# A change to a kernel

A Trainium2 kernel in Tile. Each change is traced through the code before it is run; then its result is given, and at the end why.

## The inputs

From the reference program:

~~~python
D_MODEL = 1024
BATCH = 1
SEQ = 512
DEPTH = 2
CHUNK = 64
N_MIXERS = 2
N_SB_LAYERS = (DEPTH + 1) // 2
N_RG_LAYERS = DEPTH // 2
SB_HEADS = 16
SB_HEAD_DIM = D_MODEL // SB_HEADS
Q_BLOCK = 128
RG_WIDTH = D_MODEL
RG_BLOCKS = 16
RG_BLOCK_DIM = RG_WIDTH // RG_BLOCKS
RG_CONV = 4
RG_C = 8.0
D_FF = 4 * D_MODEL
EPS = 1e-6
kernel_name = 'hybrid_stickbreak_rglru_encoder'
_drawn_inputs = setup_inputs
def setup_inputs(seed: int = 0) -> dict:
    key = jax.random.key(seed)
    ks = jax.random.split(key, 20)
    f32 = jnp.float32
    res_scale = (2.0 * DEPTH) ** -0.5
    x = jax.random.normal(ks[0], (BATCH, SEQ, D_MODEL), f32)
    norm_mix = 1.0 + 0.02 * jax.random.normal(ks[1], (DEPTH, D_MODEL), f32)
    norm_mlp = 1.0 + 0.02 * jax.random.normal(ks[2], (DEPTH, D_MODEL), f32)
    mlp_w1 = jax.random.normal(ks[3], (DEPTH, D_MODEL, D_FF), f32) * D_MODEL ** -0.5
    mlp_w2 = jax.random.normal(ks[4], (DEPTH, D_FF, D_MODEL), f32) * (D_FF ** -0.5 * res_scale)
    sb_w_qkv = jax.random.normal(ks[5], (N_SB_LAYERS, D_MODEL, 3 * D_MODEL), f32) * D_MODEL ** -0.5
    sb_w_o = jax.random.normal(ks[6], (N_SB_LAYERS, D_MODEL, D_MODEL), f32) * (D_MODEL ** -0.5 * res_scale)
    rg_w_in = jax.random.normal(ks[7], (N_RG_LAYERS, D_MODEL, 2 * RG_WIDTH), f32) * D_MODEL ** -0.5
    rg_conv_w = jax.random.normal(ks[8], (N_RG_LAYERS, RG_CONV, RG_WIDTH), f32) * RG_CONV ** -0.5
    rg_conv_b = 0.01 * jax.random.normal(ks[9], (N_RG_LAYERS, RG_WIDTH), f32)
    rg_w_a = jax.random.normal(ks[10], (N_RG_LAYERS, RG_BLOCKS, RG_BLOCK_DIM, RG_BLOCK_DIM), f32) * RG_BLOCK_DIM ** -0.5
    rg_b_a = 0.01 * jax.random.normal(ks[11], (N_RG_LAYERS, RG_WIDTH), f32)
    rg_w_x = jax.random.normal(ks[12], (N_RG_LAYERS, RG_BLOCKS, RG_BLOCK_DIM, RG_BLOCK_DIM), f32) * RG_BLOCK_DIM ** -0.5
    rg_b_x = 0.01 * jax.random.normal(ks[13], (N_RG_LAYERS, RG_WIDTH), f32)
    u = jax.random.uniform(ks[14], (N_RG_LAYERS, RG_WIDTH), f32, 0.9, 0.999)
    s = u ** (1.0 / RG_C)
    rg_lambda = jnp.log(s) - jnp.log1p(-s)
    rg_w_o = jax.random.normal(ks[15], (N_RG_LAYERS, RG_WIDTH, D_MODEL), f32) * (RG_WIDTH ** -0.5 * res_scale)
    norm_final = 1.0 + 0.02 * jax.random.normal(ks[16], (D_MODEL,), f32)
    return {'x': x, 'norm_mix': norm_mix, 'norm_mlp': norm_mlp, 'mlp_w1': mlp_w1, 'mlp_w2': mlp_w2,
            'sb_w_qkv': sb_w_qkv, 'sb_w_o': sb_w_o, 'rg_w_in': rg_w_in, 'rg_conv_w': rg_conv_w,
            'rg_conv_b': rg_conv_b, 'rg_w_a': rg_w_a, 'rg_b_a': rg_b_a, 'rg_w_x': rg_w_x,
            'rg_b_x': rg_b_x, 'rg_lambda': rg_lambda, 'rg_w_o': rg_w_o, 'norm_final': norm_final}
def setup_inputs(seed=0):
    import zlib
    import numpy as np
    out = dict(_drawn_inputs(seed))
    spreads = {}
    factors = {'norm_mix': 4.687,
     'norm_mlp': 3.514,
     'rg_conv_b': 13.136,
     'rg_b_a': 64.0,
     'rg_b_x': 51.19,
     'norm_final': 8.1}
    for name, (base, spread) in spreads.items():
        noise = np.random.default_rng([zlib.crc32(name.encode()), seed]).standard_normal(out[name].shape)
        drawn = base * np.exp(spread * noise) if base else spread * noise
        out[name] = __import__('jax').numpy.asarray(drawn.astype(out[name].dtype))
    for name, factor in factors.items():
        out[name] = (out[name] * factor).astype(out[name].dtype)
    return out
~~~

## The kernel

This version passes the check below. Parts that the changes do not touch are left out, as marked.

~~~python
from contextlib import ExitStack, nullcontext
from itertools import chain, count, islice
import numpy as np
import concourse.bass as bass
import concourse.tile as tile
from concourse import mybir
from concourse.masks import make_identity
from concourse._compat import with_exitstack
F32 = mybir.dt.float32
F32R = mybir.dt.float32r
AF = mybir.ActivationFunctionType
ALU = mybir.AluOpType
PSUM = bass.MemoryType.PSUM
P = 128
S = 512
D = 1024
C = D // P
DFF = 4096
H = 16
HD = 64
EPS = 1e-6
# ... lines 22 to 37 stand in the diff
    ctx: ExitStack,
    tc: tile.TileContext,
    xT: bass.AP,
    cols: bass.AP,
    w_qk: bass.AP,
    w_v: bass.AP,
    w_so: bass.AP,
    w_in: bass.AP,
    w_gate: bass.AP,
    w_ro: bass.AP,
    w_m1: bass.AP,
    w_m2: bass.AP,
    w_last: bass.AP,
    g_final: bass.AP,
    out: bass.AP,
):
    nc = tc.nc
    V, A, G, PE = nc.vector, nc.scalar, nc.gpsimd, nc.tensor
    const = ctx.enter_context(tc.tile_pool(name="const", bufs=1))
    wpool = ctx.enter_context(tc.tile_pool(name="wpool", bufs=4))
    work = ctx.enter_context(tc.tile_pool(name="work", bufs=2))
    psum = ctx.enter_context(tc.tile_pool(name="psum", bufs=2, space=PSUM))
    TAGS = ("acc", "acc", "t", "t", "o", "o")
    turn = [0]
    def bank(tag=None):
        if tag is None:
            tag = TAGS[turn[0] % len(TAGS)]
            turn[0] += 1
        return psum.tile([P, S], F32, tag=tag, name=f"ps_{tag}")
    def f(ap):
        return ap.bitcast(F32)
    colt = const.tile([P, cols.shape[1]], F32, tag="colt", name="colt")
    def col(name):
        o, n = COLS[name]
        return colt[:, o : o + n]
    ones = const.tile([P, P], F32, tag="ones", name="ones")
    V.memset(ones, 1.0)
    ident = const.tile([P, P], F32, tag="ident", name="ident")
    make_identity(nc, ident)
    eps_t = const.tile([P, 1], F32, tag="eps", name="eps_t")
    V.memset(eps_t, EPS)
    A.activation(work.tile([P, 1], F32, tag="rt", name="early"), eps_t, AF.Sqrt)
    xgh = const.tile([P, C, S], F32R, tag="xgh", name="xgh")
    xgl = const.tile([P, C, S], F32R, tag="xgl", name="xgl")
    bh = const.tile([P, C, S], F32R, tag="bh", name="bh")
    bl = const.tile([P, C, S], F32R, tag="bl", name="bl")
    def halves(gname, c, xc):
        g = col(gname)[:, c : c + 1]
        A.activation(xgh[:, c, :], xc, AF.Identity, scale=g)
        V.scalar_tensor_tensor(xgl[:, c, :], xc, g, f(xgh[:, c, :]), ALU.mult, ALU.subtract)
    def inv_rms(ps):
        r = work.tile([P, S], F32, tag="r", name="r")
        A.activation(r, ps, AF.Sqrt, bias=eps_t, scale=1.0 / D)
        V.reciprocal(r, r)
        return r
    class Squares:
        def __init__(self):
            self.acc = work.tile([P, S], F32, tag="ssq", name="ssq", bufs=1)
        def chunk(self, c, xc):
            if c == 0:
                A.activation(self.acc, xc, AF.Square)
            else:
                sq = work.tile([P, S], F32, tag="sq", name="sq")
                A.activation(sq, xc, AF.Square)
                G.tensor_tensor(self.acc, self.acc, sq, ALU.add)
        def inv_rms(self):
            ps = bank("z")
            PE.matmul(ps, ones, self.acc, start=True, stop=True)
            return inv_rms(ps)
    def slab_parts(src, cuts):
# ... lines 108 to 116 stand in the diff
            V.tensor_tensor(wl[:, k, :], raw[:, k, :], f(wh[:, k, :]), ALU.subtract)
        return wh, wl, fetch, part
    wpools = [wpool]
    slabs = count()
    def slab(src, cut=1, ks=range(C)):
        raw = wpool.tile([P, C, P], F32, tag="raw", name="raw", bufs=3)
        k = slice(ks.start, ks.stop)
        nc.sync.dma_start(out=raw[:, k, :], in_=src[:, k, :])
        pool = wpools[next(slabs) % len(wpools)]
        wh = pool.tile([P, C, P], F32R, tag="wh", name="wh")
        wl = pool.tile([P, C, P], F32R, tag="wl", name="wl")
        for i in range(cut):
            k = slice(ks.start + i * len(ks) // cut, ks.start + (i + 1) * len(ks) // cut)
            A.copy(wh[:, k, :], raw[:, k, :])
            V.tensor_tensor(wl[:, k, :], raw[:, k, :], f(wh[:, k, :]), ALU.subtract)
        return wh, wl
    def three(ps, ah, al, wh, wl, start, stop):
        PE.matmul(ps, wh, ah, start=start, stop=False)
        PE.matmul(ps, wl, ah, start=False, stop=False)
        PE.matmul(ps, wh, al, start=False, stop=stop)
    def dense(src, ah, al, tag=None, halves=None, ks=range(C)):
        wh, wl = halves or slab(src, ks=ks)
        ps = bank(tag)
        for k in ks:
            three(ps, ah[:, k, :], al[:, k, :], wh[:, k, :], wl[:, k, :], k == ks[0], k == ks[-1])
        return ps
    NB = S // P
# ... lines 144 to 149 stand in the diff
        actx.enter_context(tc.manual_schedule(engines={mybir.EngineType.PE}))
        later = sp.tile([P, S], F32, tag="later", name="later")
        G.memset(later, 0.0)
        G.affine_select(
            later[:, S - P :], later[:, S - P :], pattern=[[-1, P]], compare_op=ALU.is_gt,
            fill=1.0, base=0, channel_multiplier=1,
        )
        scans = []
        for i in range(3):
            sc = sp.tile([P, S + 1], F32, tag=f"scan{i}", name=f"scan{i}")
            G.memset(sc[:, S : S + 1], 1.0)
            scans.append(sc)
        lasts = []
        for i in range(2):
            both = []
            for nm in ("h", "l"):
                t = sp.tile([P, 2 * P], F32R, tag=f"last{nm}{i}", name=f"last{nm}{i}")
                G.memset(f(t[:, :P]), 0.0)
                both.append(t)
# ... lines 169 to 180 stand in the diff
            xh = hp.tile([P, S], F32R, tag=f"{tag}h", name=f"{tag}h", bufs=1)
            xl = hp.tile([P, S], F32R, tag=f"{tag}l", name=f"{tag}l", bufs=1)
            A.copy(xh, x)
            V.tensor_tensor(xl, x, f(xh), ALU.subtract)
# ... lines 185 to 201 stand in the diff
                    then(pair, ps)
                yield
# ... lines 204 to 264 stand in the diff
                [t.rearrange("p (k two) f -> p k (two f)", two=2) for t in slab(w_v[m, i], CUT)]
                for i in range(2)
            ]
            for t in range(NB):
                ts = slice(t * P, (t + 1) * P)
                ps = bank(tags[t])[:, : 2 * P]
                for k in range(C):
                    wh, wl = (u[:, k % 4, :] for u in ws[k // 4])
                    PE.matmul(ps, xgh[:, k, ts], wh, start=k == 0, stop=False)
                    PE.matmul(ps, xgh[:, k, ts], wl, start=False, stop=False)
                    PE.matmul(ps, xgl[:, k, ts], wh, start=False, stop=k == C - 1)
                    if k == C - 1:
                        vt = hp.tile([P, 4, P], F32R, tag=f"v{t}", name=f"v{t}")
                        pv = ps.rearrange("p (h d) -> p h d", h=4)
                        rc = norm["rc"][:, t : t + 1]
                        A.activation(vt[:, :, :HD], pv, AF.Identity, scale=rc)
                        V.scalar_tensor_tensor(
                            vt[:, :, HD:], pv, rc, f(vt[:, :, :HD]), ALU.mult, ALU.subtract
                        )
                        v[m, t] = vt
                    if k % 2:
                        yield
        def so_part(c):
            wh, wl = slab(w_so[c], ks=range(EARLY))
            ps = bank("acc")
            for k in range(EARLY):
                three(ps, bh[:, k, :], bl[:, k, :], wh[:, k, :], wl[:, k, :], k == 0, k == EARLY - 1)
                if k == EARLY - 1:
                    early[c] = work.tile([P, S], F32, tag="early", name="early")
                    A.copy(early[c], ps)
                yield
        def so_steps(c, tag):
            wh, wl = slab(w_so[c], CUT)
            ps = bank(tag)
            so[c] = ps, wh, wl
            for k in range(C - 2):
                three(ps, bh[:, k, :], bl[:, k, :], wh[:, k, :], wl[:, k, :], k == 0, False)
                yield
        def so_more(c, k):
# ... lines 304 to 309 stand in the diff
                for qb in range(NB):
                    n = (qb + 1) * P
                    nn = max(n, 2 * P)
                    lhsT = q[pair][j][:, qb * P : n]
# ... lines 314 to 323 stand in the diff
                        fill=0.0, base=0, channel_multiplier=1,
                    )
                    sc = scans[turns[0] % 3]
                    turns[0] += 1
                    V.tensor_tensor_scan(
                        sc[:, S - n : S][:, ::-1], keep[:, :n][:, ::-1], later[:, S - n :][:, ::-1],
                        1.0, ALU.mult, ALU.max,
                    )
                    G.tensor_tensor(wt, wt, sc[:, S - n + 1 : S + 1], ALU.mult)
# ... lines 333 to 339 stand in the diff
                tr = bank("t")
                for qb in range(kb, NB):
                    PE.transpose(
                        tr[:, (qb - kb) * P : (qb - kb + 1) * P],
                        w[pair, j, qb][:, kb * P : (kb + 1) * P], ident,
                    )
                if kb < NB - 1:
                    th = hp.tile([P, S], F32R, tag="th", name="th", bufs=3)
                    tl = hp.tile([P, S], F32R, tag="tl", name="tl", bufs=3)
                    dh, dl, q0 = th[:, :n], tl[:, :n], kb * P
                    ready[j, kb] = dh, dl, q0
                else:
                    mh, ml = lasts[j]
                    dh, dl, q0 = mh[:, P:], ml[:, P:], (kb - 1) * P
                    ready[j, kb] = mh, ml, q0
                A.copy(dh, tr[:, :n])
                V.tensor_tensor(dl, tr[:, :n], f(dh), ALU.subtract)
            def times(j, kb):
                if kb == 0:
                    po[j] = bank("o")
                mh, ml, q0 = ready[j, kb]
                vt = v[pair // 2, kb][:, pair % 2 * 2 + j, :]
                PE.matmul(po[j][:, q0:], vt, mh, start=kb == 0, stop=False)
                PE.matmul(po[j][:, q0:], vt, ml, start=False, stop=kb == NB - 1)
                if kb == NB - 1:
                    tmp = hp.tile([HD, S], F32, tag="otmp", name="otmp", bufs=1)
                    A.copy(tmp, po[j][HD:, :])
                    V.tensor_tensor(o[half[j], :], po[j][:HD, :], tmp, ALU.add)
            order = [(j, kb) for j in range(2) for kb in range(NB)]
            for i, g in enumerate(order):
                turn(*g)
                yield
                if i > 1:
                    times(*order[i - 2])
                    yield
            for g in order[-2:]:
                times(*g)
                yield
            A.copy(bh[:, pair, :], o)
            G.tensor_tensor(bl[:, pair, :], o, f(bh[:, pair, :]), ALU.subtract)
# ... lines 380 to 385 stand in the diff
                values = v_steps(p // 2)
            fill += qk(p)
            if p == 1:
                fill += [(v_steps(0), 2 * C)]
            else:
                fill += [(islice(values, C), C)]
        fill += [(so_part(c), EARLY) for c in (4, 5)]
# ... lines 393 to 406 stand in the diff
            (start + i * span / n, x, i)
            for x, (gen, n, start, span) in enumerate(chains) for i in range(n)
# ... lines 409 to 416 stand in the diff
                done += 1
        for _, x, _ in due[done:]:
# ... lines 419 to 452 stand in the diff
            ps = dense(w_m1[layer, q4 * C + c], xgh, xgl)
            if r is None:
                r = sq.inv_rms()
            t = mp.tile([P, S], F32, tag="t", name="t", bufs=3)
            V.scalar_tensor_tensor(t, ps, 0.0, r, ALU.max, ALU.mult)
            A.activation(bh[:, c, :], t, AF.Square)
            u = mp.tile([P, S], F32, tag="u", name="u")
            G.tensor_tensor(u, t, t, ALU.mult)
            G.tensor_tensor(bl[:, c, :], u, f(bh[:, c, :]), ALU.subtract)
        return r
    wctx = ExitStack()
    wpools[:] = [wpool, wpool, wctx.enter_context(tc.tile_pool(name="wmore", bufs=2))]
    with tc.tile_pool(name="mlp0", bufs=2) as mp:
        r = None
        for q4 in range(NQ):
            r = up(mp, 0, q4, r, sq)
            if q4 < NQ - 1:
                for c in range(C):
                    add_x(c, dense(w_m2[0, q4 * C + c], bh, bl))
            else:
                sq = residual(w_m2[0, q4 * C : (q4 + 1) * C], "mix1")
    with ExitStack() as rctx:
        rp1 = rctx.enter_context(tc.tile_pool(name="rp1", bufs=1))
        rp2 = rctx.enter_context(tc.tile_pool(name="rp2", bufs=2))
        rctx.enter_context(tc.manual_schedule(engines={mybir.EngineType.PE}))
        lam = col("lam")
# ... lines 479 to 483 left out
        V.tensor_scalar(ab, lam, -1.0, None, ALU.mult)
        V.tensor_tensor(ab, ab, lam, ALU.max)
        A.activation(pp, ab, AF.Sigmoid, scale=-1.0)
        V.tensor_scalar(den, pp, -1.0, 2.0, ALU.mult, ALU.add)
        V.reciprocal(den, den)
        V.tensor_tensor(s1, pp, den, ALU.mult)
        V.tensor_tensor(s2, s1, s1, ALU.mult)
        V.tensor_scalar(pl, s2, 1.0 / 17, 1.0 / 15, ALU.mult, ALU.add)
        for n in (13, 11, 9, 7, 5, 3, 1):
            V.tensor_tensor(pl, pl, s2, ALU.mult)
            V.tensor_scalar(pl, pl, 1.0 / n, None, ALU.add)
        V.tensor_tensor(pl, pl, s1, ALU.mult)
        V.tensor_scalar(den, lam, -1.0, 0.0, ALU.mult, ALU.max)
        V.scalar_tensor_tensor(c8, pl, 2.0, den, ALU.mult, ALU.add)
        V.tensor_scalar(c4, c8, RG_C * 0.5, None, ALU.mult)
        V.tensor_scalar(c8, c8, -RG_C, None, ALU.mult)
        graws = []
        for i in range(2):
            t = rp1.tile([P, 2, P], F32, tag=f"graw{i}", name=f"graw{i}")
            G.memset(t, 0.0)
            graws.append(t)
        def gate_weights(c):
            raw = graws[c % 2]
            for j in range(2):
                a = slice(j * HD, (j + 1) * HD)
                nc.sync.dma_start(out=raw[a, :, a], in_=w_gate[a, c])
            wh = rp2.tile([P, 2, P], F32R, tag="gh", name="gh", bufs=3)
            wl = rp2.tile([P, 2, P], F32R, tag="gl", name="gl", bufs=3)
            A.copy(wh, raw)
            V.tensor_tensor(wl, raw, f(wh), ALU.subtract)
            return wh, wl
# ... lines 515 to 517 left out
        def after(act):
            return tc.issue_after(act.ins) if act is not None else nullcontext()
        xc, aa, om, z, hs, gin = {}, {}, {}, {}, {}, {}
        turns = [0, 0]
        def dense_in(i):
            nonlocal r
            ps = dense(w_in[i], xgh, xgl, tag=("acc", "t")[turns[0] % 2])
            turns[0] += 1
            if r is None:
                r = sq.inv_rms()
            return ps
        def conv(c):
# ... lines 530 to 535 left out
            x0 = xc[c]
# ... lines 537 to 547 left out
        def gates(c):
# ... lines 549 to 551 left out
            for i in range(2):
                pi = bank("oozz"[turns[1] % 4])
                turns[1] += 1
                PE.matmul(pi, gh[:, i, :], xch, start=True, stop=False)
                PE.matmul(pi, gl[:, i, :], xch, start=False, stop=False)
                PE.matmul(pi, gh[:, i, :], xcl, start=False, stop=True)
                pg.append(pi)
            with after(mark):
                A.activation(aa[c], pg[0], AF.Sigmoid, bias=col("b_a")[:, c : c + 1])
                sig = A.activation(om[c], pg[1], AF.Sigmoid, bias=col("b_x")[:, c : c + 1])
            V.tensor_tensor(xc[c], om[c], xc[c], ALU.mult)
        def recur(chunks):
            nonlocal mark
            for c in chunks:
                a0 = rp2.tile([P, S], F32, tag="a0", name="a0")
                th = rp2.tile([P, S], F32, tag="tanh", name="tanh")
                with after(sig):
                    ex = A.activation(th, aa[c], AF.Tanh, scale=c4[:, c : c + 1])
                with after(ex):
                    ex = A.activation(a0, aa[c], AF.Exp, scale=c8[:, c : c + 1])
                V.scalar_tensor_tensor(a0, a0, 1.0, th, ALU.add, ALU.mult)
                G.tensor_scalar(aa[c], a0, -1.0, 1.0, ALU.mult, ALU.add)
                V.scalar_tensor_tensor(om[c], a0, 2.0, a0, ALU.subtract, ALU.mult)
            for c in chunks:
                with after(ex):
                    mark = A.activation(om[c], om[c], AF.Sqrt, scale=-1.0)
                V.tensor_tensor(xc[c], xc[c], om[c], ALU.mult)
                V.tensor_tensor_scan(om[c], aa[c], xc[c], 0.0, ALU.mult, ALU.add)
                hs[c] = om[c]
        def gate(c):
            ps = dense_in(c)
            z[c] = rp1.tile([P, S], F32, tag="z", name="z", bufs=6)
            V.tensor_tensor(z[c], ps, r, ALU.mult)
        def gated(chunks):
            for c in chunks:
                with after(mark):
                    A.activation(z[c], z[c], AF.Gelu_apprx_tanh)
                V.tensor_tensor(z[c], hs[c], z[c], ALU.mult)
                A.copy(bh[:, c, :], z[c])
                G.tensor_tensor(bl[:, c, :], z[c], f(bh[:, c, :]), ALU.subtract)
# ... lines 592 to 598 left out
        ):
            what(c)
        begun = {}
        for c in range(4):
            wh, wl = slab(w_ro[c])
            begun[c] = bank("oozz"[c]), wh, wl
        for k in range(C):
            for c in range(4):
                ps, wh, wl = begun[c]
                three(ps, bh[:, k, :], bl[:, k, :], wh[:, k, :], wl[:, k, :], k == 0, k == C - 1)
    sq = residual(w_ro, "mlp1", begun)
    wctx.close()
    wpools[:] = [wpool]
    with tc.tile_pool(name="mlp1", bufs=2) as mp, tc.tile_pool(name="last", bufs=1) as lp, \
            tc.tile_pool(name="lastw", bufs=5) as lw:
        r = None
        for q4 in range(NQ - 1):
            r = up(mp, 1, q4, r, sq)
            for c in range(C):
                add_x(c, dense(w_m2[1, q4 * C + c], bh, bl))
        gb = lp.tile([P, D], F32, tag="gb", name="gb")
        nc.sync.dma_start(out=gb, in_=g_final.broadcast_to([P, D]))
        up(mp, 1, NQ - 1, r, sq)
        xt = lp.tile([P, NB, D], F32, tag="xt", name="xt")
        for t in range(NB):
            for h in range(2):
# ... lines 625 to 631 stand in the diff
        bias = lp.tile([P, NB], F32, tag="bias", name="bias")
        for h in range(2):
            ws = []
            for k in range(C // 2):
                raw = wpool.tile([P, C, P], F32, tag="raw", name="raw", bufs=3)
                nc.sync.dma_start(out=raw, in_=w_last[h, k])
                wh = lw.tile([P, C, P], F32R, tag="wh", name="wh")
                A.copy(wh, raw)
                wl = lw.tile([P, C, P], F32R, tag="wl", name="wl")
                V.tensor_tensor(wl, raw, f(wh), ALU.subtract)
                ws.append([t.rearrange("p (k f) e -> p k (f e)", k=2) for t in (wh, wl)])
            for t in range(NB):
                ts = slice(t * P, (t + 1) * P)
                final = h == 1 and t == NB - 1
                units = [(0, 2 * P), (2 * P, S)] if final else [(0, S)]
                for i, (e0, e1) in enumerate(units):
                    ps = bank()[:, : e1 - e0]
                    for k in range(C):
                        wh, wl = (w[:, k % 2, e0:e1] for w in ws[k // 2])
                        PE.matmul(ps, bh[:, k, ts], wh, start=k == 0, stop=False)
                        PE.matmul(ps, bh[:, k, ts], wl, start=False, stop=False)
                        PE.matmul(ps, bl[:, k, ts], wh, start=False, stop=k == C - 1)
                    y = xt[:, t, h * S + e0 : h * S + e1]
                    g = gb[:, h * S + e0 : h * S + e1]
                    V.tensor_tensor(y, y, ps, ALU.add)
                    junk = work.tile([P, S], F32, tag="sq", name="junk")
                    A.activation(junk[:, : e1 - e0], y, AF.Square, accum_out=ss[:, t, h + i : h + i + 1])
                    if i + 1 < len(units):
                        V.tensor_tensor(ss[:, t, 0:1], ss[:, t, 0:1], ss[:, t, 1:2], ALU.add)
                    if h == 0 or i + 1 < len(units):
                        G.tensor_tensor(y, y, g, ALU.mult)
                if h == 0:
                    continue
                rt = work.tile([P, 1], F32, tag="rt", name="rt")
                V.tensor_scalar(bias[:, t : t + 1], ss[:, t, 0:1], 1.0 / D, EPS, ALU.mult, ALU.add)
                last = len(units)
                A.activation(
                    rt, ss[:, t, last : last + 1], AF.Sqrt, bias=bias[:, t : t + 1], scale=1.0 / D
                )
                V.reciprocal(rt, rt)
                y = xt[:, t, :]
                A.activation(y[:, :S], y[:, :S], AF.Copy, scale=rt)
                nc.sync.dma_start(out=out[ts, :S], in_=y[:, :S])
                e0 = S + units[-1][0]
                V.scalar_tensor_tensor(y[:, e0:], y[:, e0:], rt, gb[:, e0:], ALU.mult, ALU.mult)
                if final:
                    V.tensor_scalar(y[:, S:e0], y[:, S:e0], rt, None, ALU.mult)
                nc.sync.dma_start(out=out[ts, S:], in_=y[:, S:])
COLS = {}
_n = 0
for _name, _w in (
    ("mix0", C), ("mix1", C), ("mlp0", C), ("mlp1", C), ("conv", 4 * C),
# ... lines 684 to 687 left out
def _slabs(w):
    k, n = w.shape
    w = w.reshape(k // D, C, P, n // P, P).transpose(0, 3, 2, 1, 4)
# ... lines 691 to 693 left out
def kernel(**inputs):
# ... lines 695 to 698 left out
    cols = [
# ... lines 700 to 703 left out
    arrays = {
        "xT": np.ascontiguousarray(g["x"][0].T.reshape(C, P, S).transpose(1, 0, 2)),
        "cols": np.ascontiguousarray(np.concatenate([_col(v) for v in cols], axis=1)),
# ... lines 707 to 724 left out
    args = [
        nc.dram_tensor(f"in_{k}", a.shape, mybir.dt.from_np(a.dtype), kind="ExternalInput").ap()
        for k, a in arrays.items()
    ]
    args.append(nc.dram_tensor("out_0", (S, D), F32, kind="ExternalOutput").ap())
# ... lines 730 to 733 left out
~~~

## The check

Each version is built for the chip and then run in the instruction-level simulator with its race detector on. The run must end, and the outputs must be finite and agree with the reference within bounds. A version can fail by a data race, a semaphore race, a deadlock, NaN or inf, wrong values, a read of memory that it has not written, or a refusal by the build. The simulator fills memory that was never written with NaN and refuses most reads of bytes that still belong to an earlier tile. Tile gives a tile its slot at its first write; tiles of one tag take their slots in the order in which the code first writes them, while other ready work may be reordered; a deadlock over slots is found when the kernel is built.

## Change 1, to the kernel above

~~~diff
--- before.py
+++ after.py
@@ -22,16 +22,19 @@
 RG_C = 8.0
 SCALE = HD ** -0.5
 START = [
-    ("x", 0), ("q", 0), ("k", 0), ("x", 1), ("x", 2), ("q", 1), ("x", 3), ("k", 1),
-    ("x", 4), ("q", 2), ("x", 5), ("k", 2), ("x", 6), ("x", 7),
+    ("x", 0), ("q", 0), ("k", 0), ("s", 0), ("x", 1), ("q", 1), ("k", 1), ("x", 2), ("s", 1), ("x", 3),
+    ("s", 2), ("x", 4), ("q", 2), ("k", 2), ("x", 5), ("x", 6), ("x", 7), ("n", 0), ("n", 1), ("s", 3),
+    ("s", 4), ("s", 5), ("s", 6), ("s", 7),
 ]
 FIRST = [(0, 0), (0, 1), (1, 0), (1, 1), *((i, k) for k in range(2, C) for i in range(2))]
 WARM = 10
 CUT = 2
-PACE = 24
+PACE = 23.7
 SCORE0, SCORES = 12, 19
-VAL0, VALS = 39, 21
-BROAD = 4
+VAL0, VALS = 35, 21
+LESS = 4
+SUMS = 4
+BROAD = 8
 EARLY = 5
 @with_exitstack
 def hybrid_encoder(
@@ -108,9 +111,9 @@
         raw = wpool.tile([P, C, P], F32, tag="raw", name="raw", bufs=3)
         wh = wpool.tile([P, C, P], F32R, tag="wh", name="wh")
         wl = wpool.tile([P, C, P], F32R, tag="wl", name="wl")
-        def fetch(i):
+        def fetch(i, queue=nc.sync):
             k = slice(*cuts[i : i + 2])
-            A.dma_start(out=raw[:, k, :], in_=src[:, k, :])
+            queue.dma_start(out=raw[:, k, :], in_=src[:, k, :])
         def part(i):
             k = slice(*cuts[i : i + 2])
             A.copy(wh[:, k, :], raw[:, k, :])
@@ -144,6 +147,10 @@
     PAIRS = H // 2
     half = [slice(0, HD), slice(HD, P)]
     so, early = {}, {}
+    home = ctx.enter_context(tc.tile_pool(name="home", bufs=1))
+    HOMES = (*(("keep", 4),) * 4, *(("w3", 3),) * 3, ("osum", 1))
+    def home_tile(tag, n, name):
+        return home.tile([P, S], F32, tag=tag, name=name, bufs=n)
     with ExitStack() as actx:
         hp = actx.enter_context(tc.tile_pool(name="hp", bufs=2))
         sp = actx.enter_context(tc.tile_pool(name="sp", bufs=1))
@@ -169,12 +176,12 @@
             lasts.append(both)
         q, kh, kl, v, w = {}, {}, {}, {}, {}
         norm = {}
-        def stacked(tag, parts, queue=nc.sync):
+        def stacked(tag, parts):
             both = []
             for j in range(2):
                 t = hp.tile([P, S], F32R, tag=f"{tag}{j}", name=f"{tag}{j}")
                 for a, part in zip(half, parts):
-                    queue.dma_start(out=f(t[a, :]), in_=f(part[half[j], :]))
+                    nc.sync.dma_start(out=f(t[a, :]), in_=f(part[half[j], :]))
                 both.append(t)
             return both
         def parted(x, tag):
@@ -185,17 +192,30 @@
             return xh, xl
         def q_halves(pair, ps):
             q[pair] = stacked("q", parted(ps, "x"))
+        def first_halves(pq, pk):
+            qh, ql = parted(pq, "x")
+            h = hp.tile([P, S], F32R, tag="th", name="th", bufs=3)
+            l = hp.tile([P, S], F32R, tag="tl", name="tl", bufs=3)
+            A.copy(h, pk)
+            V.tensor_tensor(l, pk, f(h), ALU.subtract)
+            q[0], kh[0], kl[0] = [], [], []
+            for j in range(2):
+                for tag, two, to in (("q", (qh, ql), q), ("kh", (h, h), kh), ("kl", (l, l), kl)):
+                    t = hp.tile([P, S], F32R, tag=f"{tag}{j}", name=f"{tag}{j}")
+                    for a, part in zip(half, two):
+                        nc.sync.dma_start(out=f(t[a, :]), in_=f(part[half[j], :]))
+                    to[0].append(t)
         def k_halves(pair, ps):
             ks = hp.tile([P, S], F32, tag="ks", name="ks", bufs=1)
             V.tensor_tensor(ks, ps, norm["r"], ALU.mult)
             h, l = parted(ks, "x")
-            kh[pair] = stacked("kh", (h, h), nc.sync if pair else A)
+            kh[pair] = stacked("kh", (h, h))
             kl[pair] = stacked("kl", (l, l))
         def xg_step(ps, k, wh, wl):
             three(ps, xgh[:, k, :], xgl[:, k, :], wh[:, k, :], wl[:, k, :], k == 0, k == C - 1)
-        def qk_steps(i, pair, then):
-            wh, wl = slab(w_qk[i, pair], CUT)
-            ps = bank("acc")
+        def qk_steps(i, pair, then, halves=None, tag="acc"):
+            wh, wl = halves or slab(w_qk[i, pair], CUT)
+            ps = bank(tag)
             for k in range(C):
                 xg_step(ps, k, wh, wl)
                 if k == C - 1:
@@ -204,61 +224,67 @@
         warm = bank("z")
         for _ in range(WARM):
             PE.matmul(warm[:, :P], ones, ones, start=True, stop=True)
-        xcs = [
-            hp.tile([P, S], F32, tag=tag, name="x0", bufs=n)
-            for tag, n in (*(("keep", 4),) * 4, *(("w3", 3),) * 3, ("osum", 1))
-        ]
+        xcs = [home_tile(tag, n, "x0") for tag, n in HOMES]
         parts = [slab_parts(w_qk[i, 0], (0, 2, 4, 8)) for i in range(2)]
+        parts.append(slab_parts(w_qk[0, 1], (0, 4, 8)))
         first = [bank("acc") for _ in range(2)]
-        for i in range(3):
-            for j in range(2):
-                parts[j][2](i)
-        for c in range(C):
-            nc.sync.dma_start(out=xcs[c], in_=xT[:, c, :])
-            if c == 0:
-                nc.sync.dma_start(out=colt, in_=cols)
-        for kind, i in START:
-            if kind == "x":
-                halves("mix0", i, xcs[i])
-            else:
-                parts["qk".index(kind)][3](i)
+        sums = work.tile([P, S], F32, tag="ssq", name="ssq", bufs=1)
+        odd = hp.tile([P, S], F32, tag="ks", name="odd", bufs=1)
+        sqs = [sums, odd, *(sc[:, :S] for sc in scans)]
+        sqs += [work.tile([P, S], F32, tag=tag, name="sq") for tag in ("sq", "sq", "r")]
+        others = {getattr(mybir.EngineType, e) for e in ("Activation", "DVE", "Pool", "SP")}
+        with tc.manual_schedule(engines=others):
+            for i in range(2):
+                for j in range(2):
+                    parts[j][2](i, A)
+            for c in range(C):
+                nc.sync.dma_start(out=xcs[c], in_=xT[:, c, :])
+                if c == 0:
+                    nc.sync.dma_start(out=colt, in_=cols)
+                if c == 4:
+                    for j in range(2):
+                        parts[j][2](2)
+            for i in range(2):
+                parts[2][2](i)
+            for kind, c in START:
+                if kind == "x":
+                    halves("mix0", c, xcs[c])
+                elif kind != "s":
+                    parts["qkn".index(kind)][3](c)
+                else:
+                    A.activation(sqs[c], xcs[c], AF.Square)
+                    if c > 1:
+                        e, acc = ((G, sums), (V, odd))[c % 2]
+                        e.tensor_tensor(acc, acc, sqs[c], ALU.add)
+            V.tensor_tensor(sums, sums, odd, ALU.add)
+            first_halves(*first)
         for i, k in FIRST:
             xg_step(first[i], k, *parts[i][:2])
-        q_halves(0, first[0])
-        odd = hp.tile([P, S], F32, tag="ks", name="odd", bufs=1)
-        ssq = Squares()
-        for c in range(0, C, 2):
-            ssq.chunk(c, xcs[c])
-            if c == 0:
-                A.activation(odd, xcs[1], AF.Square)
-            else:
-                sq = work.tile([P, S], F32, tag="sq", name="sq")
-                A.activation(sq, xcs[c + 1], AF.Square)
-                V.tensor_tensor(odd, odd, sq, ALU.add)
-        V.tensor_tensor(ssq.acc, ssq.acc, odd, ALU.add)
         def inverse():
             pc = bank("z")
             for t in range(NB):
                 PE.matmul(
-                    pc[:, t : t + 1], ssq.acc[:, t * P : (t + 1) * P], ones[:, 0:1],
+                    pc[:, t : t + 1], sums[:, t * P : (t + 1) * P], ones[:, 0:1],
                     start=True, stop=True,
                 )
             rc, rp, rn = (work.tile([P, NB], F32, tag=n, name=n, bufs=1) for n in ("rc", "rp", "rn"))
-            A.activation(rc, pc[:, :NB], AF.Sqrt, bias=eps_t, scale=1.0 / D)
-            V.reciprocal(rc, rc)
             diag = work.tile([P, S], F32, tag="sq", name="diag")
-            for t in range(NB):
-                V.tensor_scalar(diag[:, t * P : (t + 1) * P], ident, rc[:, t : t + 1], None, ALU.mult)
-            V.tensor_scalar(rp, rc, SCALE, None, ALU.mult)
-            V.tensor_scalar(rn, rc, -SCALE, None, ALU.mult)
+            with tc.high_priority():
+                A.activation(rc, pc[:, :NB], AF.Sqrt, bias=eps_t, scale=1.0 / D)
+                V.reciprocal(rc, rc)
+                for t in range(NB):
+                    ts = slice(t * P, (t + 1) * P)
+                    V.tensor_scalar(diag[:, ts], ident, rc[:, t : t + 1], None, ALU.mult)
+                V.tensor_scalar(rp, rc, SCALE, None, ALU.mult)
+                V.tensor_scalar(rn, rc, -SCALE, None, ALU.mult)
             norm.update(rc=rc, rp=rp, rn=rn)
             yield
             pr = bank("z")
             PE.matmul(pr, ones, diag, start=True, stop=True)
             r = work.tile([P, S], F32, tag="r", name="r")
-            A.copy(r, pr)
+            with tc.high_priority():
+                A.copy(r, pr)
             norm["r"] = r
-            k_halves(0, first[1])
             yield
         def v_steps(m, tags=("acc",) * NB):
             ws = [
@@ -304,6 +330,32 @@
             ps, wh, wl = so[c]
             three(ps, bh[:, k, :], bl[:, k, :], wh[:, k, :], wl[:, k, :], False, k == C - 1)
             yield
+        def so_late(c, tag, k0):
+            ps = bank(tag)
+            so[c] = ps, *late[c]
+            for k in range(k0, C - 1):
+                wh, wl = late[c]
+                three(ps, bh[:, k, :], bl[:, k, :], wh[:, k, :], wl[:, k, :], k == k0, False)
+                yield
+        class Spread:
+            def __init__(self, tiles, k0):
+                self.tiles = [t.rearrange("p (k f) -> p k f", f=P) for t in tiles]
+                self.k0 = k0
+            def __getitem__(self, at):
+                k = at[1] - self.k0
+                return self.tiles[k // 4][:, k % 4, :]
+        def late_slab(c, k0, tags):
+            raw = wpool.tile([P, C, P], F32, tag="raw", name="raw", bufs=3)
+            nc.sync.dma_start(out=raw[:, k0:, :], in_=w_so[c][:, k0:, :])
+            n = (C - k0 + 3) // 4
+            tiles = [hp.tile([P, S], F32R, tag=t, name=t) for t in tags]
+            for i in range(n):
+                a, b = k0 + 4 * i, min(k0 + 4 * i + 4, C)
+                h, l = (t[:, : (b - a) * P].rearrange("p (k f) -> p k f", f=P) for t in tiles[i::n])
+                A.copy(h, raw[:, a:b, :])
+                V.tensor_tensor(l, raw[:, a:b, :], f(h), ALU.subtract)
+            late[c] = Spread(tiles[:n], k0), Spread(tiles[n:], k0)
+        late = {}
         turns = [0]
         def score_steps(pair):
             for j in range(2):
@@ -314,10 +366,14 @@
                     z = bank("z")
                     PE.matmul(z[:, :nn], lhsT, kh[pair][j][:, :nn], start=True, stop=False)
                     PE.matmul(z[:, :nn], lhsT, kl[pair][j][:, :nn], start=False, stop=True)
-                    keep = hp.tile([P, S], F32, tag="keep", name="keep", bufs=4)
-                    wt = hp.tile([P, n], F32, tag=f"w{qb}", name=f"w{qb}", bufs=3)
+                    keep = home_tile("keep", 4, "keep")
+                    pool = home if qb == NB - 1 else hp
+                    wt = pool.tile([P, n], F32, tag=f"w{qb}", name=f"w{qb}", bufs=3)
+                    if pair == 0:
+                        V.tensor_tensor(keep[:, :n], z[:, :n], norm["r"][:, :n], ALU.mult)
+                        z = keep
+                    A.activation(wt, z[:, :n], AF.Sigmoid, scale=norm["rp"][:, qb : qb + 1])
                     A.activation(keep[:, :n], z[:, :n], AF.Sigmoid, scale=norm["rn"][:, qb : qb + 1])
-                    A.activation(wt, z[:, :n], AF.Sigmoid, scale=norm["rp"][:, qb : qb + 1])
                     t = wt[:, qb * P : n]
                     G.affine_select(
                         t, t, pattern=[[-1, P]], compare_op=ALU.is_gt,
@@ -333,7 +389,7 @@
                     w[pair, j, qb] = wt
                     yield
         def value_steps(pair):
-            o = hp.tile([P, S], F32, tag="osum", name="osum", bufs=1)
+            o = home_tile("osum", 1, "osum")
             po, ready = {}, {}
             def turn(j, kb):
                 n = S - kb * P
@@ -380,6 +436,11 @@
             yield
         fill = []
         def qk(pair):
+            if pair == 1:
+                return [
+                    (qk_steps(0, pair, q_halves, parts[2][:2], "t"), C),
+                    (qk_steps(1, pair, k_halves, None, "o"), C),
+                ]
             return [(qk_steps(1, pair, k_halves), C), (qk_steps(0, pair, q_halves), C)]
         for p in range(1, PAIRS):
             if p > 1 and p % 2 == 0:
@@ -393,14 +454,16 @@
         fill += [(so_steps(c, "acc"), C - 2) for c in (0, 1)]
         fill += [(so_steps(c, "z"), C - 2) for c in (2, 3)]
         fill += [(so_more(c, C - 2), 1) for c in range(4)]
+        LATE = sum(n for _, n in fill)
+        fill += [(so_late(4, "t", EARLY), 2), (so_late(5, "t", EARLY), 2), (so_late(6, "o", 0), C - 1)]
         chains = []
         for p in range(PAIRS):
+            less = LESS * (p == PAIRS - 1)
             chains += [
-                [score_steps(p), 8, SCORE0 + PACE * p, SCORES],
-                [value_steps(p), 17, VAL0 + PACE * p, VALS],
+                [score_steps(p), 8, SCORE0 + PACE * p, SCORES - less],
+                [value_steps(p), 17, VAL0 + PACE * p, VALS - less],
             ]
         inv = inverse()
-        next(inv)
         steps = chain(*(g for g, _ in fill))
         n_fill = sum(n for _, n in fill)
         due = sorted(
@@ -409,8 +472,19 @@
         )
         done = 0
         for i in range(n_fill):
+            if i == LATE - 26:
+                late_slab(4, EARLY, ("kh0", "kl0"))
+                late_slab(5, EARLY, ("kh1", "kl1"))
+            if i == LATE - 14:
+                late_slab(6, 0, ("q0", "q1", "kh0", "kh1"))
+            if i == LATE:
+                x = [home_tile(tag, n, "x") for tag, n in HOMES[:7]]
+                for c in range(7):
+                    nc.sync.dma_start(out=x[c], in_=xT[:, c, :])
+                for c in early:
+                    G.tensor_tensor(x[c], x[c], early[c], ALU.add)
             next(steps)
-            if i == BROAD:
+            if i in (SUMS, BROAD):
                 next(inv)
             while done < len(due) and due[done][0] < i + 1:
                 next(chains[due[done][1]][0])
@@ -419,34 +493,23 @@
             next(chains[x][0])
         for gen in (steps, *(c[0] for c in chains)):
             assert next(gen, None) is None
-        k = C - 1
-        so_next = {}
-        for c0 in (0, 2):
-            for c in (c0, c0 + 1):
-                ps, wh, wl = so[c]
-                PE.matmul(ps, wh[:, k, :], bh[:, k, :], start=False, stop=False)
-                PE.matmul(ps, wl[:, k, :], bh[:, k, :], start=False, stop=False)
-            for c in (c0, c0 + 1):
-                ps, wh, wl = so[c]
-                PE.matmul(ps, wh[:, k, :], bl[:, k, :], start=False, stop=True)
-                so_next[c + 4] = slab(w_so[c + 4], CUT, range(EARLY if c + 4 in early else 0, C))
-    xpool = ctx.enter_context(tc.tile_pool(name="xpool", bufs=1))
-    x = xpool.tile([P, C, S], F32, tag="x", name="x")
-    for c in range(C):
-        nc.sync.dma_start(out=x[:, c, :], in_=xT[:, c, :])
+        for c in range(C - 1):
+            for _ in so_more(c, C - 1):
+                pass
+            if c == 0:
+                so_next = {C - 1: slab(w_so[C - 1], CUT)}
+        x.append(home_tile(*HOMES[7], "x"))
+        nc.sync.dma_start(out=x[7], in_=xT[:, 7, :])
     def add_x(c, ps):
-        V.tensor_tensor(x[:, c, :], x[:, c, :], ps, ALU.add)
-    for c in early:
-        G.tensor_tensor(x[:, c, :], x[:, c, :], early[c], ALU.add)
-    def residual(srcs, gname, begun={}, ready={}, early={}):
+        V.tensor_tensor(x[c], x[c], ps, ALU.add)
+    def residual(srcs, gname, begun={}, ready={}):
         sq = Squares()
         for c in range(C):
-            ks = range(EARLY if c in early else 0, C)
-            add_x(c, begun[c][0] if c in begun else dense(srcs[c], bh, bl, None, ready.get(c), ks))
-            halves(gname, c, x[:, c, :])
-            sq.chunk(c, x[:, c, :])
+            add_x(c, begun[c][0] if c in begun else dense(srcs[c], bh, bl, halves=ready.get(c)))
+            halves(gname, c, x[c])
+            sq.chunk(c, x[c])
         return sq
-    sq = residual(w_so, "mlp0", so, so_next, early)
+    sq = residual(w_so, "mlp0", so, so_next)
     NQ = DFF // D
     def up(mp, layer, q4, r, sq):
         for c in range(C):
@@ -625,7 +688,7 @@
                 pt = bank("z")
                 for c in range(4):
                     PE.transpose(
-                        pt[:, c * P : (c + 1) * P], x[:, 4 * h + c, t * P : (t + 1) * P], ident
+                        pt[:, c * P : (c + 1) * P], x[4 * h + c][:, t * P : (t + 1) * P], ident
                     )
                 A.copy(xt[:, t, h * S : (h + 1) * S], pt)
         ss = lp.tile([P, NB, 3], F32, tag="ss", name="ss")
~~~

### Trace

1. The hunks, in order.
 - Constants: `START` gains "s" and "n" entries. `PACE` 23.7, `VAL0` 35, `LESS` 4, `SUMS` 4, `BROAD` 8.
 - `fetch` takes a queue.
 - Pool `home`: tags keep 4, w3 3, osum 1, each [128, 512] fp32.
 - `stacked` loses its queue. `first_halves` is new and reads two PSUM tiles, writing tags xh, xl, th, tl, q, kh and kl.
 - `qk_steps` takes halves and a tag.
 - Start-up: a third slab, squares in `sums`, `odd`, the scans, two "sq" and one "r"; a `manual_schedule` block for ACT, DVE, Pool and SP; `first_halves` called.
 - `inverse` reads `sums` and no longer calls `k_halves`.
 - `so_late`, `Spread` and `late_slab` use hp tags kh0, kl0, kh1, kl1, q0, q1 and banks "t" and "o".
 - `score_steps`: `keep` and `w3` in `home`; pair 0 multiplied by r.
 - `value_steps`: osum in `home`.
 - Fill and chains: late steps, x loaded at `LATE`.
 - Tail: `x` is a list of eight tiles; final transposes index it.

2. Late counts. Fill for p = 1..7: 7·16 + 16 + 6·8 = 176. `so_part` adds 10 (186), `so_steps` 24 (210), `so_more` 4, so `LATE` = 214. The late steps add 2 + 2 + 7, giving `n_fill` = 225. `so_late(4)` runs k = 5, 6 and `so_late(6)` runs k = 0..6, which match the 2 and `C - 1` declared.

3. Do the x tiles block a later `keep`? Pair 7 scores start at 12 + 165.9 = 177.9 with span 15; the last is due at 191.0, before 214. `w3` tiles of pair 7 are last read by `turn(1, 3)`, chain index 12, due at 200.9 + 12 = 212.9, run at i = 212. x[0..6] therefore come after every `keep` and `w3` use in the code. x[7] takes osum after the chain's last step, due at 216.9. No cycle here.

4. Does `for _, x, _ in due[done:]:` overwrite the list `x` made at i = 214? It would if the slice had an entry. The largest due value is 216.9 and the loop reaches i = 224, so `due[done:]` is empty and `x` stays a list. The inner `for x, (gen, ...)` sits in a generator expression with its own scope.

5. Banks near the end. so 0 and 1 hold "acc" from 186 on, and so 2 and 3 hold "z" from 198, after the last score at 191. `so_late(4)` and `so_late(5)` take "t" at 214 and 216, after the last transpose at i = 212. `so_late(6)` takes "o" at 218; the last `times` is due at 215.9. The dense product for c = 7 takes "acc" after `add_x(0, ...)` has read it. Consistent.

6. `late_slab`. For c = 4, k0 = 5: n = (8 − 5 + 3)//4 = 1, a = 5, b = 8, 384 columns, and `Spread` reads chunks k − 5 = 0..2. For c = 6, n = 2: i = 0 writes tiles 0 and 2, i = 1 writes tiles 1 and 3; `tiles[:2]` are the high halves and `tiles[2:]` the low ones. At i = 188 the kh/kl slots of pair 6 are free, since its scores end near 171. At i = 200 kh1 takes pair 7's slot, last read at 191. The written columns cover those read.

7. Values and norms. `next(inv)` runs at i = 4 and i = 8; `k_halves(1)` is called at i = 15 and the first score at i = 12, so `norm["r"]`, `rc`, `rp` and `rn` exist. v for m = 0 is complete at i = 31, and value pair 0 starts at 35. For m = 3 it is complete at 175, and pair 6 starts at 177.2. Pair 0's scores multiply z by r along the key axis into `keep`; `wt` is computed from `keep` before `keep` is overwritten. The algebra replaces the old normalisation of k.

8. Squares. c = 0 and 1 write `sums` and `odd`; c = 2..7 write the three scans' first 512 columns, two "sq" and one "r". In `START` each "s" c is visited once, with c = 0 and 1 first. Column 512 of each scan, set to 1.0, is outside `sc[:, :S]`. The sum is complete before `inverse` reads it.

9. `first_halves` in the order of the code. The tiles come from `first = [bank("acc") for _ in range(2)]`, which writes nothing. Inside the manual block the last line is `first_halves(*first)`. It calls `parted(pq, "x")`, whose lines are `A.copy(xh, x)` and `V.tensor_tensor(xl, x, f(xh), ALU.subtract)`, then `A.copy(h, pk)` and `V.tensor_tensor(l, pk, f(h), ALU.subtract)`. Both PSUM tiles are read.

10. Who writes `first[0]` and `first[1]` before that? The only writers are `for i, k in FIRST:` / `xg_step(first[i], k, *parts[i][:2])`, and these lines stand after the `with` block, hence after the call. The earlier PE work is `warm`, in bank tag "z". `parts[j][3]` writes only SBUF slabs and `halves` writes only `xgh` and `xgl`. The removed lines held the opposite order: `q_halves(0, first[0])` followed the loop, and `k_halves(0, first[1])` was reached later still, from the second `next(inv)`.

11. Could scheduling put the matmuls first? Tile derives read-after-write from the accesses already traced. When `A.copy(xh, pq)` is traced, the tile has no earlier write, so no edge leads from the matmul to the copy. The matmul with k = 0 is traced later and becomes a write after a read, which orders it behind the copy. The manual block keeps ACT and DVE in code order; it does not turn a later write into an earlier one. The copy thus reads a tile that has had no write and, as slots are given at first write, no slot of its own.

12. Consequence. The first "acc" tiles of the kernel are these two, so the bank holds no earlier matmul result either. If the read were simulated, the bytes would be NaN and would reach q[0], kh[0] and kl[0]. A build that rejects a tile with a reader but no earlier writer reports the same unwritten read. No later line rewrites q[0] or kh[0]: `qk` starts at pair 1.

13. Weighing. Late slots, banks, the reused name `x`, the slab halves and pair 0's scaling all close. The read of `first` before its only writer is fixed by the code order on every schedule and comes at the start of attention. The forecast is a failure by reading memory never written; NaN and a build-time stop over the missing slot are the less likely names for the same fault.

Verdict before the run: it reads memory that it has not written, or goes out of bounds (chance of passing: 4 in 100).

### Result

The version read memory that it had not written, or went out of bounds.

~~~text
RuntimeError: Attempt to read data for psum tensor ps_acc_141 (id: 2) accessed memory that's uninitialized
~~~

## Trying a fix

Steps 9 to 11 found this fault. The message's PSUM tensor `ps_acc_141` carries the name that `bank("acc")` gives, so it is likely `first[0]`, whose reader `first_halves(*first)` precedes `xg_step`. The call has to follow the `FIRST` loop; nothing before that loop needs its output.

~~~diff
--- before.py
+++ after.py
@@ -258,7 +258,7 @@
                         e.tensor_tensor(acc, acc, sqs[c], ALU.add)
             V.tensor_tensor(sums, sums, odd, ALU.add)
-            first_halves(*first)
         for i, k in FIRST:
             xg_step(first[i], k, *parts[i][:2])
+        first_halves(*first)
         def inverse():
             pc = bank("z")
~~~

Both accumulations now end before the copies read them, so each copy has a matmul to wait for. The halves leave the manual block, as `q_halves` stood in the passing kernel; tags th and tl have three slots, q, kh and kl two, so no slot cycle appears. No tile is added. What remains is a fault hidden behind this early stop, in the late slabs or the `home` slots, where the recount of indices and slots closes. Chance of passing: 86 in 100.

The patched version passed the check.

The patched version passed, so the moved call cures the fault and no second one surfaced. It was not run on a chip. The patch gives up the manual order of the halves on ACT, DVE and SP. Keeping `first_halves(*first)` in the block and moving the `FIRST` loop in ahead of it would be a way to keep that order. The clean run bears out the recount of late slabs and `home` slots only for this build.

## Why change 1 failed

The deciding rule is Tile's: a tile's writer has to be traced before its first reader, since Tile draws dependencies from accesses in traced order. The version before the change was protected by calling `q_halves(0, first[0])` after the loop and `k_halves(0, first[1])` later, from `inverse`.

A chip would be harmed (not run): the Trainium skill's PSUM page says that PSUM data persists across kernels within a process and that the first kernel of a fresh process reads 0.0, so `q[0]`, `kh[0]` and `kl[0]` would be made from leftovers or zeros, and no line rebuilds them for pair 0.

The trace in hindsight. Steps 9 and 10 decided it. Two statements fall to the first message. Step 11's "no slot of its own" is false: the kernel was built, and the read reached a placed tensor. Step 12's "If the read were simulated, the bytes would be NaN and would reach q[0]" is false: the read was simulated and refused as uninitialized. Recounted and standing: 176, 186, 210, 214 and 225; last score 191.0; `turn(1, 3)` at 212.9; chain end 216.9. The result settles the doubt between a build stop, NaN and an unwritten read. Step 11 took the effect of `manual_schedule` from its name, but the missing edge does not need it. The trace named no second fault, and the patched version showed none.

To carry over. When a consumer is moved ahead into a new block or helper, check that every tile it reads has its writer traced above that read; a tile declared earlier is not a tile written, and, outside a loop, Tile does not by itself order a reader behind a writer that the code names later.
